# A change to a kernel

A Trainium2 kernel in raw Bass for eight cores. Each change is traced through the code before it is run; then its result is given, and at the end why.

## The inputs

From the reference program:

~~~python
D_MODEL = 1024
BATCH = 32
SEQ = 256
DEPTH = 2
DEC_BATCH = 4
DEC_SEQ = 2048
PAST_LEN = 256
GRID_W = 64
POOL_WIDTH = D_MODEL // 4
POOL_GROUPS = 4
POOL_GROUP_DIM = POOL_WIDTH // POOL_GROUPS
POOL_WINDOWS = (2, 4, 8, 16)
HY_WIDTH = D_MODEL // 4
HY_ORDER = 2
HY_DIRS = 2
HY_BANDS = 16
HY_EMB = 1 + 2 * HY_BANDS
HY_FFN = 64
HY_SHORT = 3
HY_TARGET = 1e-2
HY_FAST = 0.3
HY_SLOW = 1.5
NA_HEAD_DIM = 64
NA_WIDTH = D_MODEL // 2
NA_HEADS = NA_WIDTH // NA_HEAD_DIM
NA_MAX_KH = 8
NA_KW = 16
MIX_WIDTH = POOL_WIDTH + HY_WIDTH + NA_WIDTH
IN_WIDTH = POOL_WIDTH + (HY_ORDER + 1) * HY_WIDTH + 3 * NA_WIDTH
D_FF = 4 * D_MODEL
N_MOD = 6
NORM_EPS = 1e-6
Q_BLOCK = 128
def setup_inputs(seed: int = 0) -> dict:
    key = jax.random.key(seed)
    ks = jax.random.split(key, 32)
    f32 = jnp.float32
    D = D_MODEL
    def nrm(k, shape, scale):
        return scale * jax.random.normal(k, shape, f32)
    return {
        "x_prompt": nrm(ks[0], (BATCH, SEQ, D), 1.0),
        "x_sample": nrm(ks[1], (DEC_BATCH, DEC_SEQ, D), 1.0),
        "cache_k": nrm(ks[2], (DEC_BATCH, DEPTH, PAST_LEN, NA_HEADS, NA_HEAD_DIM), 1.0),
        "cache_v": nrm(ks[3], (DEC_BATCH, DEPTH, PAST_LEN, NA_HEADS, NA_HEAD_DIM), 1.0),
        "c": nrm(ks[4], (DEC_BATCH, D), 1.0),
        "c_ctx": nrm(ks[5], (D,), 1.0),
        "norm1_g": 1.0 + nrm(ks[6], (DEPTH, D), 0.02),
        "norm2_g": 1.0 + nrm(ks[7], (DEPTH, D), 0.02),
        "w_mod": nrm(ks[8], (DEPTH, D, N_MOD * D), 0.5 * D ** -0.5),
        "b_mod": nrm(ks[9], (DEPTH, N_MOD * D), 0.01),
        "w_in": nrm(ks[10], (DEPTH, D, IN_WIDTH), D ** -0.5),
        "pool_w": nrm(ks[11], (DEPTH, POOL_GROUPS, POOL_GROUP_DIM, POOL_GROUP_DIM), POOL_GROUP_DIM ** -0.5),
        "pool_scale": 1.0 + nrm(ks[12], (DEPTH, POOL_WIDTH), 0.1),
        "hy_conv_w": nrm(ks[13], (DEPTH, HY_SHORT, (HY_ORDER + 1) * HY_WIDTH), HY_SHORT ** -0.5),
        "hy_conv_b": nrm(ks[14], (DEPTH, (HY_ORDER + 1) * HY_WIDTH), 0.01),
        "hy_f1_w": nrm(ks[15], (DEPTH, HY_EMB, HY_FFN), 2.0 * HY_EMB ** -0.5),
        "hy_f1_b": nrm(ks[16], (DEPTH, HY_FFN), 0.1),
        "hy_f1_freq": 1.0 + nrm(ks[17], (DEPTH, HY_FFN), 0.1),
        "hy_f2_w": nrm(ks[18], (DEPTH, HY_FFN, HY_FFN), 2.0 * HY_FFN ** -0.5),
        "hy_f2_b": nrm(ks[19], (DEPTH, HY_FFN), 0.1),
        "hy_f2_freq": 1.0 + nrm(ks[20], (DEPTH, HY_FFN), 0.1),
        "hy_f3_w": nrm(ks[21], (DEPTH, HY_FFN, HY_DIRS * HY_ORDER * HY_WIDTH), HY_FFN ** -0.5),
        "hy_bias": nrm(ks[22], (DEPTH, HY_ORDER, HY_WIDTH), 0.1),
        "q_norm_g": 1.0 + nrm(ks[23], (DEPTH, NA_HEAD_DIM), 0.02),
        "k_norm_g": 1.0 + nrm(ks[24], (DEPTH, NA_HEAD_DIM), 0.02),
        "rel_bias": nrm(ks[25], (DEPTH, NA_HEADS, 2 * NA_MAX_KH - 1, 2 * NA_KW - 1), 0.1),
        "w_out": nrm(ks[26], (DEPTH, MIX_WIDTH, D), MIX_WIDTH ** -0.5),
        "w_up": nrm(ks[27], (DEPTH, D, D_FF), D ** -0.5),
        "w_down": nrm(ks[28], (DEPTH, D_FF, D), D_FF ** -0.5),
    }
~~~

## The kernel

This version passes the check below. Parts that the changes do not touch are left out, as marked.

~~~python
import numpy as np
import ml_dtypes
import concourse.bass as bass
import concourse.mybir as mybir
from concourse.bass_utils import run_bass_kernel_spmd
F32 = mybir.dt.float32
BF16 = mybir.dt.bfloat16
ALU = mybir.AluOpType
AF = mybir.ActivationFunctionType
AX = mybir.AxisListType
NPBF = ml_dtypes.bfloat16
D = 1024
# ... lines 13 to 23 left out
PL = 94
# ... lines 25 to 30 left out
class Arena:
# ... lines 32 to 37 left out
    def _alloc(self, name, shape, dt, off):
        self.n += 1
        return self.nc.alloc_sbuf_tensor_at(f"{name}_{self.n}", list(shape), dt, offset=off)
# ... lines 41 to 53 left out
    def s(self, name, shape, dt):
        t = self._alloc(name, shape, dt, self.cur)
        self.cur += self._bytes(shape, dt)
        assert self.cur <= self.TOP, f"SBUF overflow at {name}: {self.cur}"
        return t
    def reset(self, to=None):
        self.cur = self.persist if to is None else to
    def at(self, name, shape, dt, off):
        return self._alloc(name, shape, dt, off)
    def mark(self):
        return self.cur
def key_rows(j):
    return (0 if j <= 3 else 2 * j - 3), (32 if j >= 12 else 2 * j + 6)
def keys_of(i):
    return [j for j in range(16) if key_rows(j)[0] < 2 * i + 2 and key_rows(j)[1] > 2 * i]
# ... lines 69 to 71 left out
def bias_col(j):
    t = bias_table(j)
    return 64 * (sum(n for _, n in BIAS_TAB[:t]) + key_rows(j)[0] - 2 * j - BIAS_TAB[t][0])
# ... lines 75 to 80 left out
    def at(self, n):
        return self.base + n
def build_nc():
    nc = bass.Bass("TRN2", target_bir_lowering=False)
    def din(name, shape, dt=F32):
        return nc.dram_tensor(name, list(shape), dt, kind="ExternalInput").ap()
# ... lines 87 to 114 left out
    y_out = nc.dram_tensor("y", [NT, D], F32, kind="ExternalOutput").ap()
    k_out = nc.dram_tensor("kout", [2, NT, 512], F32, kind="ExternalOutput").ap()
    v_out = nc.dram_tensor("vout", [2, NT, 512], F32, kind="ExternalOutput").ap()
    khat = nc.dram_tensor("khat", [2, 2, 8, 128, 1024], F32, kind="Internal").ap()
    pe, act, dve, pool, sp = nc.tensor, nc.scalar, nc.vector, nc.gpsimd, nc.sync
    A = Arena(nc)
# ... lines 121 to 136 left out
    PRE_X = A.mark()
    xT = A.p("xT", [128, NCH, NT], F32)
    HT_OFF = A.mark()
# ... lines 140 to 175 left out
    def wsrc(src, r0, r1, c0, c1):
        return src[r0:r1, c0:c1].rearrange("(k p) c -> p k c", p=128)
    wn_ld = sig("wn_ld")
    def pool_prefetch(kind, l, hh=0):
        if kind == "pool":
            pool.dma_start(out=WN[:, :, 0:256], in_=wsrc(w_in[l], 0, D, 0, 256)).then_inc(wn_ld.h, 16)
            return 1
        if kind == "attn":
            for part in range(3):
                c0 = 1024 + part * 512 + hh * 256
                pool.dma_start(out=WN[:, :, part * 256:(part + 1) * 256],
                               in_=wsrc(w_in[l], 0, D, c0, c0 + 256)).then_inc(wn_ld.h, 16)
            return 3
        if kind == "hyena":
# ... lines 190 to 202 left out
    def prologue():
# ... lines 204 to 315 left out
        def pe_prog():
# ... lines 317 to 366 left out
            for li, (wmat, kdim, src) in enumerate(((w1, 33, zT), (w2, 128, h1))):
# ... lines 368 to 400 left out
        def act_prog():
            act.activation(out=sigm[:, :], in_=sm(C_COND, 8), func=AF.Sigmoid).then_inc(sg_done.h, 1)
            for li, dst in enumerate((h1, h2)):
# ... lines 404 to 436 left out
        def dve_prog():
            dve.memset(w2[:, :], 0.0).then_inc(w2_zero.h, 1)
            dve.wait_ge(sg_done.h, sg_done.at(1))
            dve.tensor_tensor(out=silu_c[:, :], in0=sigm[:, :], in1=sm(C_COND, 8),
                              op=ALU.mult).then_inc(silu_done.h, 1)
            for li in range(2):
                dve.tensor_tensor(out=fb[:, li:li + 1], in0=sfilt[:, 2 * li:2 * li + 1],
                                  in1=sfilt[:, 2 * li + 1:2 * li + 2], op=ALU.mult).then_inc(fb_done.h, 1)
            dve.wait_ge(fb_done.h, fb_done.at(2))
            for li in range(2):
                for b in range(4):
                    dve.wait_ge(sine_mm.h, sine_mm.at(li * 4 + b + 1))
                    dve.tensor_scalar(out=pre[:, b * 512:(b + 1) * 512], in0=SB[b % 2],
                                      scalar1=sfilt[:, 2 * li + 1:2 * li + 2], scalar2=fb[:, li:li + 1],
                                      op0=ALU.mult, op1=ALU.add).then_inc(sine_pre.h, 1)
# ... lines 452 to 454 left out
                dve.tensor_scalar(out=tmp[:, :], in0=pre[:, :], scalar1=1.0 / TWO_PI, scalar2=MAGIC,
                                  op0=ALU.mult, op1=ALU.add).then_inc(sine_dve.h, 1)
                dve.wait_ge(sine_dve.h, sine_dve.at(3 * li + 1))
                dve.tensor_scalar(out=tmp[:, :], in0=tmp[:, :], scalar1=MAGIC, scalar2=-TWO_PI,
                                  op0=ALU.subtract, op1=ALU.mult).then_inc(sine_dve.h, 1)
# ... lines 460 to 467 left out
            for l in range(2):
                for t in range(16):
                    g = l * 16 + t
                    for cb in range(2):
# ... lines 472 to 475 left out
                        dve.tensor_tensor(
                            out=kd[:, t, cb * 512:(cb + 1) * 512].rearrange("p (h c) -> p h c", h=2),
                            in0=KB[cb].rearrange("p (h c) -> p h c", h=2), in1=dcy_b,
                            op=ALU.mult).then_inc(kd_ev.h, 1)
# ... lines 480 to 486 left out
                dve.reciprocal(out=rnf[:, :], in_=rnf[:, :]).then_inc(rnf_done.h, 1)
                dve.wait_ge(rn_done.h, rn_done.at(l + 1))
                for t in range(16):
                    u1, u2 = t1[t % 2], t2[t % 2]
                    dve.tensor_tensor(out=u1[:, :], in0=kd[:, t, 0:512], in1=rn[:, 0:512],
                                      op=ALU.mult).then_inc(ad_step.h, 1)
                    dve.scalar_tensor_tensor(out=u2[:, :], in0=kd[:, t, 512:1024], scalar=sm(C_TAU0 + t),
                                             in1=rn[:, 512:1024], op0=ALU.mult,
                                             op1=ALU.mult).then_inc(ad_step.h, 1)
# ... lines 496 to 503 left out
            dve.scalar_tensor_tensor(out=modA[:, 0, 0:8], in0=modv[:, 0, 8:16], scalar=1.0,
                                     in1=sm(C_N1G, 8), op0=ALU.add, op1=ALU.mult)
            for l in range(2):
                for which, tap in enumerate((0, 2)):
                    dve.tensor_scalar(out=nw[:, l, which * 6:(which + 1) * 6],
                                      in0=sm(l * PL + C_CW + tap * 6, 6), scalar1=sm(C_FLAG), scalar2=-1.0,
                                      op0=ALU.mult, op1=ALU.mult)
# ... lines 511 to 526 left out
    def ada_scale(l, which):
        cg, cs = ((C_N1G, 8), (C_N2G, 32))[which]
        dve.wait_ge(mod_sum.h, mod_sum.base)
        dve.scalar_tensor_tensor(out=modA[:, l, which * 8:(which + 1) * 8], in0=modv[:, l, cs:cs + 8],
                                 scalar=1.0, in1=sm(l * PL + cg, 8), op0=ALU.add, op1=ALU.mult)
    mod_sum = sig("mod_sum")
    def rmsnorm(l, which):
# ... lines 534 to 551 left out
        def act_prog():
            def squares(b):
                bs = slice(b * 512, (b + 1) * 512)
# ... lines 555 to 558 left out
            for b in range(4):
                bs = slice(b * 512, (b + 1) * 512)
# ... lines 561 to 568 left out
                act.activation(out=rstd[b % 2][:, :], in_=lnv[b % 2][:, :], func=AF.Exp,
# ... lines 570 to 575 left out
        def dve_prog():
            def squares(b):
                bs = slice(b * 512, (b + 1) * 512)
                for k in range(1, 8, 2):
                    i = dve.tensor_tensor(out=hT[:, k, bs], in0=xT[:, k, bs], in1=xT[:, k, bs], op=ALU.mult)
                i.then_inc(sq_dve.h, 1)
            squares(0)
            for b in range(4):
                bs = slice(b * 512, (b + 1) * 512)
# ... lines 585 to 587 left out
                for k in range(8):
# ... lines 589 to 591 left out
                    dve.scalar_tensor_tensor(out=tmpn[n % 4][:, :], in0=xT[:, k, bs],
                                             scalar=modA[:, l, which * 8 + k:which * 8 + k + 1],
                                             in1=rstd[b % 2][:, :], op0=ALU.mult,
                                             op1=ALU.mult).then_inc(xs_done.h, 1)
# ... lines 596 to 601 left out
    def wout_load(l, wo, rows):
        for n, row0 in enumerate(rows):
# ... lines 604 to 616 left out
    def dve_wout(l, gate_col):
        for n in range(32):
            dc, b = n // 4, n % 4
            bs = slice(b * 512, (b + 1) * 512)
            dve.wait_ge(wo_mm.h, wo_mm.at(n + 1))
            dve.scalar_tensor_tensor(out=xT[:, dc, bs], in0=BANKS[n % 4],
                                     scalar=modv[:, l, gate_col + dc:gate_col + dc + 1], in1=xT[:, dc, bs],
                                     op0=ALU.mult, op1=ALU.add).then_inc(x_upd.h, 1)
    def pool_phase(l):
        A.reset()
        lo = l * PL
# ... lines 628 to 641 left out
            for g in range(4):
                gp, gl = g // 2, g % 2
                pool.dma_start(out=wblk[gl * 64:(gl + 1) * 64, gp, gl * 64:(gl + 1) * 64],
                               in_=pool_w[l, g]).then_inc(wblk_ld.h, 16)
            pool.wait_ge(up_mm.h, up_mm.at(16))
            return pool_prefetch("attn", l, 0)
        def pe_prog():
            pe.wait_ge(wn_ld.h, wn_ld.base)
            for i in range(16):
                if i >= 2:
                    ev = (up_ev0, up_ev1)[i % 2]
                    pe.wait_ge(ev.h, ev.at(i // 2))
                for k in range(8):
                    m = pe.matmul(BANKS[i % 2][:, 0:256], lhsT=hT[:, k, i * 128:(i + 1) * 128],
                                  rhs=WN[:, k, 0:256], start=(k == 0), stop=(k == 7))
                m.then_inc(up_mm.h, 1)
            pe.wait_ge(apool_ld.h, apool_ld.at(16))
            pe.wait_ge(up_ev0.h, up_ev0.at(8))
            pe.wait_ge(up_ev1.h, up_ev1.at(8))
            for n in range(16):
                b, gp, gl = n // 4, (n // 2) % 2, n % 2
                g = gp * 2 + gl
                if n >= 4:
                    ev = (band_ev0, band_ev1)[gl]
                    pe.wait_ge(ev.h, ev.at(n // 2 - 1))
                for jl in range(4):
                    j = b * 4 + jl
                    rs = [r for r in (-1, 0, 1) if 0 <= j + r < 16]
                    for r in rs:
                        m = pe.matmul(BANKS[n % 4][:, jl * 128:(jl + 1) * 128],
                                      lhsT=upool[:, j + r, gp * 128:(gp + 1) * 128],
                                      rhs=apool[:, pid_pool(j), r + 1, g, :], start=(r == rs[0]),
                                      stop=(r == rs[-1]))
                m.then_inc(band_mm.h, 1)
            pe.wait_ge(wblk_ld.h, wblk_ld.at(64))
            pe.wait_ge(band_ev0.h, band_ev0.at(8))
            pe.wait_ge(band_ev1.h, band_ev1.at(8))
            for n in range(8):
                b, gp = n // 2, n % 2
                if n >= 4:
                    pe.wait_ge(yp_ev.h, yp_ev.at(n - 3))
                pe.matmul(BANKS[n % 4], lhsT=wblk[:, gp, :], rhs=pooledT[:, gp, b * 512:(b + 1) * 512],
                          start=True, stop=True).then_inc(yp_mm.h, 1)
        def act_prog():
            for i in range(0, 16, 2):
                act.wait_ge(up_mm.h, up_mm.at(i + 1))
                act.copy(out=upool[:, i, :], in_=BANKS[0][:, 0:256]).then_inc(up_ev0.h, 1)
            for n in range(0, 16, 2):
                b, gp = n // 4, (n // 2) % 2
                act.wait_ge(band_mm.h, band_mm.at(n + 1))
                act.copy(out=pooledT[0:64, gp, b * 512:(b + 1) * 512],
                         in_=BANKS[n % 4][0:64, :]).then_inc(band_ev0.h, 1)
            for n in range(8):
                b, gp = n // 2, n % 2
                act.wait_ge(yp_mm.h, yp_mm.at(n + 1))
                act.activation(out=ypT[:, gp, b * 512:(b + 1) * 512], in_=BANKS[n % 4], func=AF.Identity,
                               scale=sm(lo + C_PSC + gp)).then_inc(yp_ev.h, 1)
        def dve_prog():
            dve.memset(wblk[:, :, :], 0.0).then_inc(wblk_zero.h, 1)
            for i in range(1, 16, 2):
                dve.wait_ge(up_mm.h, up_mm.at(i + 1))
                dve.tensor_copy(out=upool[:, i, :], in_=BANKS[1][:, 0:256]).then_inc(up_ev1.h, 1)
            for n in range(1, 16, 2):
                b, gp = n // 4, (n // 2) % 2
                dve.wait_ge(band_mm.h, band_mm.at(n + 1))
                dve.tensor_copy(out=pooledT[64:128, gp, b * 512:(b + 1) * 512],
                                in_=BANKS[n % 4][64:128, :]).then_inc(band_ev1.h, 1)
        sp_prog()
        n_wn = pool_prog()
        pe_prog()
        act_prog()
        dve_prog()
        closes(apool_ld=16, wblk_zero=1, wblk_ld=64, pup_mm=16, pup_ev0=8, pup_ev1=8, band_mm=16, band_ev0=8,
               band_ev1=8, yp_mm=8, yp_ev=8, wn_ld=16 * n_wn)
        stage_barrier()
# ... lines 717 to 722 stand in the diff
        Vaug = A.s("Vaug", [128, 16, 4, 65], BF16)
        kc_tok = A.s("kc_tok", [128, 2, 256], BF16)
        KcT = A.s("KcT", [128, 2, 256], BF16)
        Vc = A.s("Vc", [128, 2, 4, 65], BF16)
        ytok = A.s("ytok", [128, 16, 256], BF16)
        gprod = A.s("gprod", [128, 1], F32)
        gkrow = A.s("gkrow", [128, 256], F32)
        ebt_off = A.mark()
        ebt = [A.s(f"ebt{i}", [128, 60 * 64], BF16) for i in range(4)]
        markB = A.mark()
        gtmp = A.s("gtmp", [128, 2], F32)
        sq = [A.s(f"sq{i}", [128, 512], F32) for i in range(2)]
        ss = [A.s(f"ss{i}", [128, 8], F32) for i in range(2)]
        rs = [A.s(f"rs{i}", [128, 8], F32) for i in range(2)]
        knr = [A.s(f"knr{i}", [128, 256], F32) for i in range(2)]
        kn = [A.s(f"kn{i}", [128, 256], F32) for i in range(2)]
        qkb = [A.s(f"qkb{i}", [128, 512], BF16) for i in range(3)]
        vf = [A.s(f"vf{i}", [128, 256], F32) for i in range(2)]
        wmh = [A.s(f"wmh{i}", [128, 8, 256], BF16) for i in range(2)] if l == 0 else []
        wm_ld = [sig(f"wm_ld{i}") for i in range(2)]
        NHALF = 6 if l == 0 else 0
        QKB = [BANKS[3], BANKS[4], BANKS[5]]
        VB = [BANKS[0], BANKS[1]]
        QTB, KTB = psT[:, 0:256], psO[:, :].bitcast(BF16)[:, 0:256]
        def bc64(t, first, n, width):
            a_ = t[:, :]
            return bass.AP(tensor=a_.tensor, offset=a_.offset + first, ap=[[width, 128], [1, n], [0, 64]])
        ebt_ld = [sig(f"ebt_ld{i}") for i in range(4)]
        gk_ld, gt_ld, kc_ld, vc_ld = sig("gk_ld"), sig("gt_ld"), sig("kc_ld"), sig("vc_ld")
        kc_tr, kct_done, qk_mm, v_mm = sig("kc_tr"), sig("kct_done"), sig("qk_mm"), sig("v_mm")
        gprod_done, v_ev, va_done, ss_done, rs_done = (
            sig("gprod_done"), sig("v_ev"), sig("va_done"), sig("ss_done"), sig("rs_done"))
        sq_done, qkb_done, knr_done, kn_done, q_tr, k_tr, qt_done, kt_done = (
            sig("sq_done"), sig("qkb_done"), sig("knr_done"), sig("kn_done"), sig("q_tr"), sig("k_tr"),
            sig("qt_done"), sig("kt_done"))
        v_st = [sig("v_st0"), sig("v_st1")]
        k_st = [sig("k_st0"), sig("k_st1")]
        ln_ss, eb_exp = sig("ln_ss"), sig("eb_exp")
        def sp_qkv():
            sp.dma_start(out=gkrow[:, :], in_=gqk[l, :, 512:768]).then_inc(gk_ld.h, 16)
            sp.dma_start(out=gtmp[:, :], in_=gcol[l]).then_inc(gt_ld.h, 16)
            for hl in range(4):
                sp.dma_start(out=ebt[hl][:, :], in_=bias_d[l, hh * 4 + hl]).then_inc(ebt_ld[hl].h, 16)
            for i in range(16):
                ts_ = slice(i * 128, (i + 1) * 128)
                sp.wait_ge(v_ev.h, v_ev.at(i + 1))
                sp.dma_start(out=v_out[l, ts_, hh * 256:(hh + 1) * 256], in_=vf[i % 2][:, :]).then_inc(v_st[i % 2].h, 16)
                sp.wait_ge(kn_done.h, kn_done.at(i + 1))
                sp.dma_start(out=k_out[l, ts_, hh * 256:(hh + 1) * 256],
                             in_=kn[i % 2][:, :]).then_inc(k_st[i % 2].h, 16)
            for i in range(2):
                sp.wait_ge(v_st[i].h, v_st[i].at(128))
                sp.wait_ge(k_st[i].h, k_st[i].at(128))
        def pool_qkv():
            pool.dma_start(out=kc_tok[:, :, :],
                           in_=cachek[l].rearrange("(t p) c -> p t c", p=128)[:, :, hh * 256:(hh + 1) * 256]
                           ).then_inc(kc_ld.h, 16)
            pool.dma_start(out=Vc[:, :, :, :],
                           in_=cachev[l].rearrange("(t p) (h c) -> p t h c", p=128, c=65)[:, :, hh * 4:(hh + 1) * 4, :]
                           ).then_inc(vc_ld.h, 16)
            def half(q):
                c0 = 3072 + (hh * 6 + q) * 256
                if q >= 2:
                    pool.wait_ge(ada_mm.h, ada_mm.at(q - 1))
                pool.dma_start(out=wmh[q % 2][:, :, :],
                               in_=wsrc(w_mod[l], 0, D, c0, c0 + 256)).then_inc(wm_ld[q % 2].h, 16)
            for q in range(min(2, NHALF)):
                half(q)
            pool.wait_ge(gk_ld.h, gk_ld.at(16))
            for i in range(16):
                p2 = i % 2
                if i in (5, 7, 9, 11) and NHALF:
                    half((i - 1) // 2)
                pool.wait_ge(v_ev.h, v_ev.at(i + 1))
                pool.tensor_copy(out=Vaug[:, i, :, 0:64],
                                 in_=vf[p2][:, :].rearrange("p (h c) -> p h c", h=4)).then_inc(va_done.h, 1)
                pool.wait_ge(knr_done.h, knr_done.at(i + 1))
                if i >= 2:
                    pool.wait_ge(k_st[p2].h, k_st[p2].at(16 * (i // 2)))
                pool.tensor_tensor(out=kn[p2][:, :], in0=knr[p2][:, :], in1=gkrow[:, :],
                                   op=ALU.mult).then_inc(kn_done.h, 1)
        def pe_qkv():
            pe.wait_ge(kc_ld.h, kc_ld.at(16))
            for t in range(2):
                for c in range(2):
                    m = pe.transpose(out=psT[:, (t * 2 + c) * 128:(t * 2 + c + 1) * 128],
                                     in_=kc_tok[:, t, c * 128:(c + 1) * 128], identity=identb[:, :])
            m.then_inc(kc_tr.h, 1)
            pe.wait_ge(wn_ld.h, wn_ld.base)
            def mm(i):
                ts_ = slice(i * 128, (i + 1) * 128)
# ... lines 814 to 852 left out
        def act_qkv():
            act.wait_ge(kc_tr.h, kc_tr.at(1))
            act.wait_ge(gt_ld.h, gt_ld.at(16))
            for t in range(2):
                act.activation(out=KcT[:, :, t * 128:(t + 1) * 128],
                               in_=psT[:, t * 256:(t + 1) * 256].rearrange("p (c k) -> p c k", c=2),
                               func=AF.Identity, scale=gtmp[:, 0:1]).then_inc(kct_done.h, 1)
            def kt(i):
# ... lines 861 to 863 left out
                act.activation(out=KT[:, :, i * 128:(i + 1) * 128],
                               in_=KTB.rearrange("p (c t) -> p c t", c=2), func=AF.Identity,
                               scale=gprod[:, 0:1]).then_inc(kt_done.h, 1)
            for i in range(16):
# ... lines 868 to 873 left out
                if i >= 2:
                    act.wait_ge(v_st[p2].h, v_st[p2].at(16 * (i // 2)))
                    act.wait_ge(va_done.h, va_done.at(i - 1))
                act.copy(out=vf[p2][:, :], in_=VB[p2][:, 0:256]).then_inc(v_ev.h, 1)
                if i >= 2:
                    kt(i - 2)
                act.wait_ge(ss_done.h, ss_done.at(i + 1))
                if i >= 2:
                    act.wait_ge(knr_done.h, knr_done.at(i - 1))
                act.activation(out=rs[p2][:, :], in_=ss[p2][:, :], func=AF.Ln, scale=1.0 / 64.0,
                               bias=eps_ap).then_inc(ln_ss.h, 1)
                act.wait_ge(ln_ss.h, ln_ss.at(i + 1))
                act.activation(out=rs[p2][:, :], in_=rs[p2][:, :], func=AF.Exp,
                               scale=-0.5).then_inc(rs_done.h, 1)
                hl, part = i // 4, i % 4
                if part == 0:
                    act.wait_ge(ebt_ld[hl].h, ebt_ld[hl].at(16))
                act.activation(out=ebt[hl][:, part * 960:(part + 1) * 960],
                               in_=ebt[hl][:, part * 960:(part + 1) * 960], func=AF.Exp).then_inc(eb_exp.h, 1)
            kt(14)
            kt(15)
        def dve_qkv():
            dve.memset(Vaug[:, :, :, 64:65], 1.0)
            dve.wait_ge(gt_ld.h, gt_ld.at(16))
            dve.tensor_tensor(out=gprod[:, :], in0=gtmp[:, 0:1], in1=gtmp[:, 1:2],
                              op=ALU.mult).then_inc(gprod_done.h, 1)
            def qt(i):
                dve.wait_ge(q_tr.h, q_tr.at(i + 1))
                dve.tensor_copy(out=QT[:, :, i * 128:(i + 1) * 128],
                                in_=QTB.rearrange("p (c t) -> p c t", c=2)).then_inc(qt_done.h, 1)
            for i in range(16):
                p2 = i % 2
                dve.wait_ge(sq_done.h, sq_done.at(i + 1))
                if i >= 2:
                    dve.wait_ge(rs_done.h, rs_done.at(i - 1))
                dve.tensor_reduce(out=ss[p2][:, :], in_=sq[p2][:, :].rearrange("p (h c) -> p h c", h=8),
                                  axis=AX.X, op=ALU.add).then_inc(ss_done.h, 1)
                if i >= 2:
                    qt(i - 2)
                dve.wait_ge(rs_done.h, rs_done.at(i + 1))
                if i >= 3:
                    dve.wait_ge(k_tr.h, k_tr.at(i - 2))
                dve.tensor_tensor(out=qkb[i % 3][:, :].rearrange("p (h c) -> p h c", h=8),
                                  in0=QKB[i % 3].rearrange("p (h c) -> p h c", h=8),
                                  in1=bc64(rs[p2], 0, 8, 8), op=ALU.mult).then_inc(qkb_done.h, 1)
                if i >= 2:
                    dve.wait_ge(kn_done.h, kn_done.at(i - 1))
                dve.tensor_tensor(out=knr[p2][:, :].rearrange("p (h c) -> p h c", h=4),
                                  in0=QKB[i % 3][:, 256:512].rearrange("p (h c) -> p h c", h=4),
                                  in1=bc64(rs[p2], 4, 4, 8), op=ALU.mult).then_inc(knr_done.h, 1)
            qt(14)
            qt(15)
            if NHALF:
                dve.wait_ge(ada_mm.h, ada_mm.at(NHALF))
                ada_rest(l, 24 + hh * 12, 36 + hh * 12)
                if hh == 1:
                    ada_scale(l, 1)
        sp_qkv()
        pool_qkv()
        pe_qkv()
        act_qkv()
        dve_qkv()
        pe.wait_ge(vc_ld.h, vc_ld.at(16))
        closes(ebt_ld0=16, ebt_ld1=16, ebt_ld2=16, ebt_ld3=16, gk_ld=16, gt_ld=16, kc_ld=16, vc_ld=16, kc_tr=1,
               kct_done=2, qk_mm=16, v_mm=16, gprod_done=1, v_ev=16, va_done=16, ss_done=16, rs_done=16,
               sq_done=16, qkb_done=16, knr_done=16, kn_done=16, q_tr=16, k_tr=16, qt_done=16, kt_done=16,
               v_st0=128, v_st1=128, k_st0=128, k_st1=128, ln_ss=16, eb_exp=16, ada_mm=NHALF)
        for s_ in wm_ld:
            s_.base += 16 * (NHALF // 2)
        stage_barrier()
        A.reset(markB)
        n_wn = pool_prefetch("attn", l, 1) if hh == 0 else pool_prefetch("hyena", l)
        wn_ld.base += 16 * n_wn
        if hh == 0:
# ... lines 948 to 1055 stand in the diff
        closes(sc_mm=80, sc_exp=80, bm_done=64, pv_mm=64, rcp_done=16, yt_done=16)
        stage_barrier()
        A.reset(markB)
        ynaT = A.s("ynaT", [128, 2, NT], BF16) if hh == 0 else kept
        y_tr, y_ev0, y_ev1 = sig("y_tr"), sig("y_ev0"), sig("y_ev1")
        def pe_out():
            for i in range(16):
                if i >= 1:
                    ev = (y_ev0, y_ev1)[(i - 1) % 2]
                    pe.wait_ge(ev.h, ev.at((i - 1) // 2 + 1))
                for c in range(2):
                    m = pe.transpose(out=psT[:, c * 128:(c + 1) * 128], in_=ytok[:, i, c * 128:(c + 1) * 128],
                                     identity=identb[:, :])
                m.then_inc(y_tr.h, 1)
            if hh == 0:
                pe.wait_ge(y_ev0.h, y_ev0.at(8))
                pe.wait_ge(y_ev1.h, y_ev1.at(8))
                pe_wout((ypT, ynaT), wo)
        def act_out():
            for i in range(0, 16, 2):
                act.wait_ge(y_tr.h, y_tr.at(i + 1))
                act.copy(out=ynaT[:, :, i * 128:(i + 1) * 128],
                         in_=psT[:, 0:256].rearrange("p (c t) -> p c t", c=2)).then_inc(y_ev0.h, 1)
        def dve_out():
            for i in range(1, 16, 2):
                dve.wait_ge(y_tr.h, y_tr.at(i + 1))
                dve.tensor_copy(out=ynaT[:, :, i * 128:(i + 1) * 128],
                                in_=psT[:, 0:256].rearrange("p (c t) -> p c t", c=2)).then_inc(y_ev1.h, 1)
            if hh == 0:
                dve_wout(l, 16)
        pe_out()
        act_out()
        dve_out()
        closes(y_tr=16, y_ev0=8, y_ev1=8)
        if hh == 0:
            closes(wo_mm=32, x_upd=32)
        stage_barrier()
        return ynaT
    def hyena_phase(l, ynaT):
        A.reset()
        A.s("kept", [128, 2, NT], BF16)
        lo = l * PL
        x1T = A.s("x1T", [128, 2, NT], BF16)
        x2T = A.s("x2T", [128, 2, NT], BF16)
        vT = A.s("vT", [128, 2, NT], BF16)
        tab = A.s("tab", [128, 2, 8, 1024], BF16)
        tab_ld = sig("tab_ld")
        tab_ld.base += 32
        sp.dma_start(out=tab[:, 0, :, :], in_=tab_d[0].rearrange("p (a m) -> p a m", a=8)).then_inc(tab_ld.h, 16)
        sp.dma_start(out=tab[:, 1, :, :], in_=tab_d[1].rearrange("p (a m) -> p a m", a=8)).then_inc(tab_ld.h, 16)
        mark = A.mark()
        ust = [A.s(f"ust{i}", [128, NT], F32) for i in range(2)]
        acc = [A.s(f"acc{i}", [128, NT], F32) for i in range(2)]
        dsts = [x1T, x1T, x2T, x2T, vT, vT]
        hu_mm, hu_ev, cv_step, cv_done = sig("hu_mm"), sig("hu_ev"), sig("cv_step"), sig("cv_done")
        def pe_proj():
            pe.wait_ge(wn_ld.h, wn_ld.base)
            for n in range(24):
                fc, b = n // 4, n % 4
                if n >= 2:
                    pe.wait_ge(hu_ev.h, hu_ev.at(2 * (n - 1)))
                for k in range(8):
                    m = pe.matmul(BANKS[b % 2], lhsT=WN[:, k, fc * 128:(fc + 1) * 128],
                                  rhs=hT[:, k, b * 512:(b + 1) * 512], start=(k == 0), stop=(k == 7))
                m.then_inc(hu_mm.h, 1)
        def act_proj():
            for n in range(24):
                fc, b = n // 4, n % 4
                bs = slice(b * 512, (b + 1) * 512)
                if fc >= 2 and b == 0:
                    act.wait_ge(cv_done.h, cv_done.at(fc - 1))
                act.wait_ge(hu_mm.h, hu_mm.at(n + 1))
                act.copy(out=ust[fc % 2][:, bs], in_=BANKS[b % 2]).then_inc(hu_ev.h, 1)
                act.activation(out=acc[fc % 2][:, bs], in_=BANKS[b % 2], func=AF.Identity,
                               scale=sm(lo + C_CW + 6 + fc), bias=sm(lo + C_CB + fc)).then_inc(hu_ev.h, 1)
        def dve_proj():
            for fc in range(6):
# ... lines 1133 to 1139 left out
                dve.scalar_tensor_tensor(out=a[:, 1:NT], in0=u[:, 0:NT - 1], scalar=sm(lo + C_CW + fc),
                                         in1=a[:, 1:NT], op0=ALU.mult, op1=ALU.add).then_inc(cv_step.h, 1)
                dve.wait_ge(cv_step.h, cv_step.at(3 * fc + 1))
                dve.scalar_tensor_tensor(out=a_hi, in0=u_lo, scalar=nw[:, l, fc:fc + 1], in1=a_hi, op0=ALU.mult,
                                         op1=ALU.add).then_inc(cv_step.h, 1)
                dve.scalar_tensor_tensor(out=a_lo, in0=u_hi, scalar=nw[:, l, 6 + fc:7 + fc], in1=a_lo,
                                         op0=ALU.mult, op1=ALU.add).then_inc(cv_step.h, 1)
                dve.wait_ge(cv_step.h, cv_step.at(3 * fc + 3))
                dve.scalar_tensor_tensor(out=dst[:, fc % 2, 0:NT - 1], in0=u[:, 1:NT],
                                         scalar=sm(lo + C_CW + 12 + fc), in1=a[:, 0:NT - 1], op0=ALU.mult,
# ... lines 1150 to 1156 left out
        A.reset(mark)
# ... lines 1158 to 1170 left out
        u_off = A.mark()
# ... lines 1172 to 1219 left out
        def pe_fft():
# ... lines 1221 to 1264 left out
            for o in range(2):
# ... lines 1266 to 1282 left out
                for kind, j in TAIL:
                    if kind == "e":
# ... lines 1285 to 1303 left out
        def dve_fft():
            def gate_sum(o, par, n):
# ... lines 1306 to 1308 left out
                dve.scalar_tensor_tensor(out=gst[n % 2][:, :], in0=every_other(vT, cc, tb * 1024 + par),
                                         scalar=sm(lo + C_HB + o * 2 + cc), in1=bank, op0=ALU.mult,
                                         op1=ALU.add).then_inc(gst_done.h, 1)
            for o in range(2):
# ... lines 1313 to 1317 left out
                for j in range(8):
# ... lines 1319 to 1336 left out
                    dve.tensor_tensor(out=uk[:, :, :, :], in0=xpm[:, :, :, :], in1=twice(0),
                                      op=ALU.mult).then_inc(u_done.h, 1)
                    dve.wait_ge(u_done.h, u_done.at(n + 1))
                    dve.tensor_tensor(out=xpm[:, :, :, :], in0=xpm[:, :, :, :], in1=twice(1),
                                      op=ALU.mult).then_inc(uv_done.h, 1)
# ... lines 1342 to 1357 left out
                for n in range(4):
# ... lines 1359 to 1365 left out
                    dve.tensor_tensor(out=every_other(dst, cc, tb * 1024 + 1), in0=gst[n % 2][:, :],
                                      in1=every_other(gate, cc, tb * 1024 + 1), op=ALU.mult).then_inc(zo_new.h, 1)
            dve_wout(l, 16)
        def pool_fft():
            for o in range(2):
# ... lines 1371 to 1381 left out
                for n in range(4):
                    cc, tb = n // 2, n % 2
                    pool.wait_ge(gst_done.h, gst_done.at(o * 8 + n + 1))
                    pool.tensor_tensor(out=every_other(dst, cc, tb * 1024), in0=gst[n % 2][:, :],
                                       in1=every_other(gate, cc, tb * 1024), op=ALU.mult).then_inc(ze_new.h, 1)
# ... lines 1387 to 1401 left out
    def mlp_phase(l):
# ... lines 1403 to 1412 left out
        loads = [(fg, kind, hf) for fg in range(4) for kind in ("up", "dn") for hf in range(2)][1:]
        nth = {key: n for n, key in enumerate(loads)}
        def last_use(fg, kind, hf):
            s = up_mm if kind == "up" else dn_mm
            return s.h, s.at(fg * 32 + hf * 16 + 16)
        def pool_prog():
            def load(n):
                fg, kind, hf = loads[n]
                if n >= 4:
                    h, v = last_use(*loads[n - 4])
                    pool.wait_ge(h, v)
                src = (wsrc(w_up[l], 0, D, fg * 1024 + hf * 512, fg * 1024 + hf * 512 + 512) if kind == "up" else
                       wsrc(w_down[l], fg * 1024, (fg + 1) * 1024, hf * 512, hf * 512 + 512))
                pool.dma_start(out=ring[n % 4][:, :, :], in_=src).then_inc(wr_ld[n % 4].h, 16)
            def square(fg, n):
# ... lines 1428 to 1432 left out
                pool.tensor_tensor(out=actv[:, fc, b * 512:(b + 1) * 512], in0=rl[g % 2][:, :],
                                   in1=rl[g % 2][:, :], op=ALU.mult).then_inc(sq_done.h, 1)
# ... lines 1435 to 1441 left out
            for fg in range(4):
                for _ in range(3 if fg == 0 else 4):
# ... lines 1444 to 1455 left out
        def pe_prog():
            def tile(fg, kind, hf):
                n = nth[fg, kind, hf]
# ... lines 1459 to 1505 left out
        def dve_prog():
            for fg in range(4):
                for n in range(32):
                    dc, b = n // 4, n % 4
                    bs = slice(b * 512, (b + 1) * 512)
                    dve.wait_ge(dn_mm.h, dn_mm.at(fg * 32 + n + 1))
                    dve.scalar_tensor_tensor(out=xT[:, dc, bs], in0=BANKS[n % 4],
                                             scalar=modv[:, l, 40 + dc:41 + dc], in1=xT[:, dc, bs], op0=ALU.mult,
# ... lines 1514 to 1612 left out
def _pool_consts(L, nblk):
# ... lines 1614 to 1616 left out
    for g, wd in enumerate((2, 4, 8, 16)):
        lo = np.clip(tl - wd // 2, 0, L - 1)
        hi = np.clip(tl + (wd - 1 - wd // 2), 0, L - 1)
        M1 = np.zeros((L, L), np.float64)
        for t_ in range(L):
            M1[t_, lo[t_]:hi[t_] + 1] = 1.0 / (hi[t_] - lo[t_] + 1)
# ... lines 1623 to 1626 left out
        for pat, j in enumerate((0, 2, 3, 15)):
            for ri, r in enumerate((-1, 0, 1)):
# ... lines 1629 to 1632 left out
def _bias_bank(rel_bias, sample):
    out = np.full((2, 8, 128, 60 * 64), np.nan, np.float32)
    for j in range(16):
        lo, hi = key_rows(j)
        k = j * 128 + np.arange(128)
        q = np.arange(lo * 64, hi * 64)
# ... lines 1639 to 1649 left out
        c0 = bias_col(j)
        old = out[:, :, :, c0:c0 + q.size]
        assert np.all(np.isnan(old) | (old == vals))
        out[:, :, :, c0:c0 + q.size] = vals
# ... lines 1654 to 1658 left out
def _consts(sample):
    key = ("c", sample)
    if key not in _CACHE:
        L, nblk = (2048, 1) if sample else (256, 8)
        zT, dec, wn, tau0 = _hyena_consts(L, nblk)
        _CACHE[key] = dict(_dft_tables(L, nblk), zT=zT, decay=dec, wn=wn, tau0=tau0, apool=_pool_consts(L, nblk))
    return _CACHE[key]
def _get_nc():
    key = "nc"
    if key not in _CACHE:
        _CACHE[key] = build_nc()
    return _CACHE[key]
def make_in_maps(inp):
# ... lines 1672 to 1693 left out
    for core in range(8):
# ... lines 1695 to 1698 left out
        for l in range(2):
            lo = l * PL
            small[:, lo + C_N1G:lo + C_N1G + 8] = _colvec(g["norm1_g"][l])
            small[:, lo + C_N2G:lo + C_N2G + 8] = _colvec(g["norm2_g"][l])
            small[:, lo + C_BMOD:lo + C_BMOD + 48] = _colvec(g["b_mod"][l])
            small[:, lo + C_PSC:lo + C_PSC + 2] = _colvec(g["pool_scale"][l])
            for tap in range(3):
                small[:, lo + C_CW + tap * 6:lo + C_CW + tap * 6 + 6] = _colvec(g["hy_conv_w"][l, tap])
            small[:, lo + C_CB:lo + C_CB + 6] = _colvec(g["hy_conv_b"][l])
            for o in range(2):
                small[:, lo + C_HB + o * 2:lo + C_HB + o * 2 + 2] = _colvec(g["hy_bias"][l, o])
# ... lines 1710 to 1750 left out
~~~

## The check

Each version is built for the chip and then run in the instruction-level simulator with its race detector on. The run must end, and the outputs must be finite and agree with the reference within bounds. A version can fail by a data race, a semaphore race, a deadlock, NaN or inf, wrong values, a read of memory that it has not written, or a refusal by the build. The simulator fills memory that was never written with NaN and refuses most reads of bytes that still belong to an earlier tile. The race detector takes semaphore waits and drains, with what follows from them, as order. Queue order serves between TensorE's matmuls and transposes, except in the row-tile case below; on another engine it does not order a compute instruction's write after an earlier compute instruction's read, whatever the distance. It also counts as data races, when nothing orders them, two engines on one PSUM bank and 32-partition quadrant, reads included; two matmuls from different row tiles of one tiling mode into one bank and quadrant; and two Pool instructions in which different Q7 cores both read or both write the same 16 partitions, the cores being counted from each operand's start partition. A wait on an engine's compute instruction covers its earlier compute instructions. Most reads of SBUF or PSUM bytes last written under another tensor's name are refused, padding included.

## Change 1, to the kernel above

~~~diff
--- before.py
+++ after.py
@@ -717,6 +717,7 @@
         return ypT
     def attn_phase(l, hh, ypT):
         A.reset()
+        kept_off = A.mark()
         kept = A.s("kept", [128, 2, NT], BF16)
         QT = A.s("QT", [128, 2, NT], BF16)
         KT = A.s("KT", [128, 2, NT], BF16)
@@ -948,108 +949,115 @@
             wo = A.at("wo", [128, 4, D], BF16, ebt_off)
             pool.wait_ge(sig("bm_done").h, sig("bm_done").at(32))
             wout_load(l, wo, (0, 512))
-        NPT, PAD, LAG = 8, 64, 2
-        PT = [A.s(f"PT{i}", [128, PAD + 768], BF16) for i in range(NPT)]
-        PTc = [A.s(f"PTc{i}", [128, 2, 512], BF16) for i in range(3)]
+        NPT, PAD, LAG = 6, 64, 1
+        PT = [[A.s(f"PT{h}_{i}", [128, PAD + 768], BF16) for i in range(NPT)] for h in range(2)]
+        PTc = [[A.at(f"PTc{h}_{i}", [128, 2, 512], BF16, kept_off + (2 * h + i) * 2048) for i in range(2)]
+               for h in range(2)]
         rcp = [A.s(f"rcp{i}", [128, 4], F32) for i in range(2)]
         psS = [psS0[:, :], psS1[:, :], psG[:, :]]
         psOs = [psO[:, :], psT[:, :].bitcast(F32)]
         sc_mm, sc_exp, bm_done, pv_mm, rcp_done, yt_done = (
             sig("sc_mm"), sig("sc_exp"), sig("bm_done"), sig("pv_mm"), sig("rcp_done"), sig("yt_done"))
         STEPS = [("ctx", u // 5) if u % 5 == 0 else ("key", u - 1 - u // 5) for u in range(20)]
-        step_of = {kind_n: s for s, kind_n in enumerate(STEPS)}
         last_key = [keys_of(i)[-1] for i in range(16)]
         last_use = [key_rows(j)[1] // 2 - 1 for j in range(16)]
-        def head(hl):
-            return hl // 2, slice((hl % 2) * 64, (hl % 2 + 1) * 64)
-        def values_at(s):
-            if not LAG <= s < 80 + LAG:
+        def step_no(hl, kind_n):
+            return (hl // 2 * 20 + STEPS.index(kind_n)) * 2 + hl % 2
+        def key_no(hl, j):
+            return (hl // 2 * 16 + j) * 2 + hl % 2
+        def values_at(m):
+            if not LAG <= m < 40 + LAG:
                 return []
-            hl, (kind, j) = (s - LAG) // 20, STEPS[(s - LAG) % 20]
-            return [(hl, i) for i in range(16) if kind == "key" and last_key[i] == j]
+            p, (kind, j) = (m - LAG) // 20, STEPS[(m - LAG) % 20]
+            return [(2 * p + h, i) for i in range(16) if kind == "key" and last_key[i] == j for h in range(2)]
+        VALUES = [v for m in range(40 + LAG) for v in values_at(m)]
+        OUTS = [(hl, i // 4) for hl, i in VALUES if i % 4 == 3]
         def pe_core():
-            def scores(s):
-                hl, (kind, j) = s // 20, STEPS[s % 20]
-                c, pr = head(hl)
-                if s >= 3:
-                    pe.wait_ge(sc_exp.h, sc_exp.at(s - 2))
-                if kind == "ctx":
-                    for t in range(2):
-                        m = pe.matmul(psS[s % 3][:, t * 512:(t + 1) * 512], lhsT=KcT[pr, c, t * 128:(t + 1) * 128],
-                                      rhs=QT[pr, c, j * 512:(j + 1) * 512], start=True, stop=True)
-                else:
-                    lo, hi = key_rows(j)
-                    n = (hi - lo) * 64
-                    for c0 in range(0, n, 512):
-                        c1 = min(n, c0 + 512)
-                        m = pe.matmul(psS[s % 3][:, c0:c1], lhsT=KT[pr, c, j * 128:(j + 1) * 128],
-                                      rhs=QT[pr, c, lo * 64 + c0:lo * 64 + c1], start=True, stop=True)
-                m.then_inc(sc_mm.h, 1)
+            def pair(m):
+                p, (kind, j) = m // 20, STEPS[m % 20]
+                if m >= 1:
+                    pe.wait_ge(sc_exp.h, sc_exp.at(max(1, 2 * m - 1)))
+                lo, hi = (8 * j, 8 * j + 8) if kind == "ctx" else key_rows(j)
+                n = (hi - lo) * 64
+                parts = [(t, 0, 512) for t in range(2)] if kind == "ctx" else [
+                    (0, c0, min(n, c0 + 512)) for c0 in range(0, n, 512)]
+                for t, c0, c1 in parts:
+                    for h in range(2):
+                        pr = slice(h * 64, (h + 1) * 64)
+                        lhsT = KcT[pr, p, t * 128:(t + 1) * 128] if kind == "ctx" else KT[pr, p, j * 128:(j + 1) * 128]
+                        m_ = pe.matmul(psS[(2 * m + h) % 3][:, t * 512 + c0:t * 512 + c1], lhsT=lhsT,
+                                       rhs=QT[pr, p, lo * 64 + c0:lo * 64 + c1], start=True, stop=True)
+                        if (t, c0, c1) == parts[-1]:
+                            m_.then_inc(sc_mm.h, 1)
             def values(hl, i):
-                u = hl * 4 + i // 4
-                pe.wait_ge(bm_done.h, bm_done.at(hl * 16 + last_key[i] + 1))
+                h, b = hl % 2, i // 4
+                pe.wait_ge(bm_done.h, bm_done.at(key_no(hl, last_key[i]) + 1))
                 if i % 4 == 0:
-                    pe.wait_ge(sc_exp.h, sc_exp.at(hl * 20 + step_of["ctx", i // 4] + 1))
-                    if u >= 2:
-                        pe.wait_ge(yt_done.h, yt_done.at(u - 1))
-                out = psOs[u % 2][:, (i % 4) * 65:(i % 4 + 1) * 65]
+                    pe.wait_ge(sc_exp.h, sc_exp.at(step_no(hl, ("ctx", b)) + 1))
+                    before = [n for n, (g, _) in enumerate(OUTS) if g % 2 == h and n < OUTS.index((hl, b))]
+                    if before:
+                        pe.wait_ge(yt_done.h, yt_done.at(before[-1] + 1))
+                out = psOs[h][:, (i % 4) * 65:(i % 4 + 1) * 65]
                 for n, j in enumerate(keys_of(i)):
                     c0 = PAD + 128 * i - 64 * key_rows(j)[0]
-                    pe.matmul(out, lhsT=PT[(hl * 16 + j) % NPT][:, c0:c0 + 128], rhs=Vaug[:, j, hl, :],
+                    pe.matmul(out, lhsT=PT[h][j % NPT][:, c0:c0 + 128], rhs=Vaug[:, j, hl, :],
                               start=(n == 0), stop=False)
                 for t in range(2):
-                    m = pe.matmul(out, lhsT=PTc[u % 3][:, t, (i % 4) * 128:(i % 4 + 1) * 128], rhs=Vc[:, t, hl, :],
-                                  start=False, stop=(t == 1))
+                    m = pe.matmul(out, lhsT=PTc[h][b % 2][:, t, (i % 4) * 128:(i % 4 + 1) * 128],
+                                  rhs=Vc[:, t, hl, :], start=False, stop=(t == 1))
                 m.then_inc(pv_mm.h, 1)
-            scores(0)
-            scores(1)
-            for s in range(80 + LAG):
-                if s + 2 < 80:
-                    scores(s + 2)
-                for hl, i in values_at(s):
+            pair(0)
+            for m in range(40 + LAG):
+                if m + 1 < 40:
+                    pair(m + 1)
+                for hl, i in values_at(m):
                     values(hl, i)
         def act_core():
             for s in range(80):
-                hl, (kind, j) = s // 20, STEPS[s % 20]
+                m, h = s // 2, s % 2
+                hl, (kind, j) = m // 20 * 2 + h, STEPS[m % 20]
                 act.wait_ge(sc_mm.h, sc_mm.at(s + 1))
                 if kind == "ctx":
-                    u = hl * 4 + j
-                    if u >= 3:
-                        act.wait_ge(pv_mm.h, pv_mm.at((u - 2) * 4))
-                    act.activation(out=PTc[u % 3][:, :, :], in_=psS[s % 3].rearrange("p (t q) -> p t q", t=2),
+                    held = (hl, j - 2) if j >= 2 else (hl - 2, j + 2)
+                    if held in OUTS:
+                        act.wait_ge(pv_mm.h, pv_mm.at(VALUES.index((held[0], 4 * held[1] + 3)) + 1))
+                    act.activation(out=PTc[h][j % 2][:, :, :], in_=psS[s % 3].rearrange("p (t q) -> p t q", t=2),
                                    func=AF.Exp, scale=0.125).then_inc(sc_exp.h, 1)
                 else:
-                    g = hl * 16 + j
                     n = (key_rows(j)[1] - key_rows(j)[0]) * 64
-                    if g >= NPT:
-                        g_ = g - NPT
-                        act.wait_ge(pv_mm.h, pv_mm.at(g_ // 16 * 16 + last_use[g_ % 16] + 1))
-                    act.activation(out=PT[g % NPT][:, PAD:PAD + n], in_=psS[s % 3][:, 0:n], func=AF.Exp,
+                    if j >= NPT:
+                        held = (hl, j - NPT)
+                    else:
+                        held = (hl - 2, max(k for k in range(16) if k % NPT == j))
+                    if held[0] >= 0:
+                        act.wait_ge(pv_mm.h, pv_mm.at(VALUES.index((held[0], last_use[held[1]])) + 1))
+                    act.activation(out=PT[h][j % NPT][:, PAD:PAD + n], in_=psS[s % 3][:, 0:n], func=AF.Exp,
                                    scale=0.125).then_inc(sc_exp.h, 1)
         def dve_core():
-            for t in PT:
-                dve.memset(t[:, 0:PAD], 0.0)
-            def out(u):
-                o = psOs[u % 2][:, 0:260].rearrange("p (i c) -> p i c", c=65)
-                hl, i0 = u // 4, u % 4 * 4
-                dve.wait_ge(pv_mm.h, pv_mm.at(u * 4 + 4))
-                dve.reciprocal(out=rcp[u % 2][:, :].rearrange("p (i c) -> p i c", c=1),
+            for h in range(2):
+                for t in PT[h]:
+                    dve.memset(t[:, 0:PAD], 0.0)
+            def out(hl, b):
+                h, n = hl % 2, OUTS.index((hl, b))
+                o = psOs[h][:, 0:260].rearrange("p (i c) -> p i c", c=65)
+                dve.wait_ge(pv_mm.h, pv_mm.at(VALUES.index((hl, 4 * b + 3)) + 1))
+                dve.reciprocal(out=rcp[h][:, :].rearrange("p (i c) -> p i c", c=1),
                                in_=o[:, :, 64:65]).then_inc(rcp_done.h, 1)
-                dve.wait_ge(rcp_done.h, rcp_done.at(u + 1))
-                dve.tensor_tensor(out=ytok[:, i0:i0 + 4, hl * 64:(hl + 1) * 64], in0=o[:, :, 0:64],
-                                  in1=bc64(rcp[u % 2], 0, 4, 4), op=ALU.mult).then_inc(yt_done.h, 1)
-            for s in range(80 + LAG):
-                if s < 80:
-                    hl, (kind, j) = s // 20, STEPS[s % 20]
-                    if kind == "key":
+                dve.wait_ge(rcp_done.h, rcp_done.at(n + 1))
+                dve.tensor_tensor(out=ytok[:, 4 * b:4 * b + 4, hl * 64:(hl + 1) * 64], in0=o[:, :, 0:64],
+                                  in1=bc64(rcp[h], 0, 4, 4), op=ALU.mult).then_inc(yt_done.h, 1)
+            for m in range(40 + LAG):
+                for h in range(2):
+                    if m < 40 and STEPS[m % 20][0] == "key":
+                        hl, j = m // 20 * 2 + h, STEPS[m % 20][1]
                         n = (key_rows(j)[1] - key_rows(j)[0]) * 64
-                        p = PT[(hl * 16 + j) % NPT][:, PAD:PAD + n]
-                        dve.wait_ge(sc_exp.h, sc_exp.at(s + 1))
+                        p = PT[h][j % NPT][:, PAD:PAD + n]
+                        dve.wait_ge(sc_exp.h, sc_exp.at(2 * m + h + 1))
                         dve.tensor_tensor(out=p, in0=p, in1=ebt[hl][:, bias_col(j):bias_col(j) + n],
                                           op=ALU.mult).then_inc(bm_done.h, 1)
-                for hl, i in values_at(s):
+                for hl, i in values_at(m):
                     if i % 4 == 3:
-                        out(hl * 4 + i // 4)
+                        out(hl, i // 4)
         pe_core()
         act_core()
         dve_core()
~~~

### Trace

1. The diff, hunk by hunk.
 - `kept_off = A.mark()` records the offset at which `kept` (128 x 2 x 2048 BF16, 8192 bytes per partition) is placed.
 - `PT` goes from 8 tiles to 2 x 6; `PTc` goes from three `A.s` tiles to four `A.at` tiles at `kept_off + (2 * h + i) * 2048`.
 - `pair(m)` interleaves two heads on row halves 0-63 and 64-127, over `psS[(2*m+h)%3]`, with `sc_exp` and `sc_mm`.
 - `values` uses `psOs[h]`, `bm_done`, `yt_done` and `pv_mm`, ordered by `VALUES` and `OUTS`.
 - `act_core` has new waits on `pv_mm`; `dve_core` is reindexed and `rcp[h]` replaces `rcp[u % 2]`.

2. Space. Before: 8 x 1664 + 3 x 2048 = 19456 bytes after `markB`. After: 12 x 1664 = 19968. Growth is 512 bytes. For l = 0 the earlier use of that region is already larger (`wmh` 8192, `sq` 4096, `knr`, `kn` and `vf` 2048 each, `qkb` 3072), so the new sum fits under a size already accepted.

3. Score banks. Can `pair(m)` overwrite a bank still being read, or collide across row tiles? Pair m writes steps 2m and 2m+1, whose buffers were last used by steps 2m-3 and 2m-2. The wait is `sc_exp.at(max(1, 2 * m - 1))`, so exps 0 to 2m-2 are done. For m=1, step 3 reuses step 0's buffer and the count is 1; for m=39, the count 77 covers step 76. The two row tiles of one pair go to different `psS` buffers, and older tiles on a buffer are ordered through ACT.

4. Can the `sc_mm` increment of head 1 meet head 0's wait? The Trainium skill's TensorE page states that MATMULs start and end in program order, so count s+1 belongs to step s. The last part of h=0 is issued before that of h=1. Closed.

5. Key windows. `key_rows` gives `last_key[i]` = max(3, min(15, i+2)) and first key max(0, min(12, i-2)). `last_use[j]` is j+2, capped at 15. With six slots, key 6 replaces key 0, last used by i=2, whose last key is 4. `held` = (hl, 0) leads to `VALUES.index((hl, 2)) + 1`, so ACT waits for that reader.

6. Does that wait deadlock? PE issues `pair(m+1)` before `values_at(m)`, and `values_at(m)` serves step m-1. `pair(m+1)` needs exp 2m, so exp at pair m may need values only up to `values_at(m-1)`. Steps are ctx 0 at 0, keys 0-3 at 1-4, ctx 1 at 5, keys 4-7 at 6-9, and so on.
 - Key 6 at m=8 needs i=2, last key 4 at step 6, served at 7: equal to m-1.
 - Key 15 at m=19 needs key 9's last use i=11, key 13 at step 17, served at 18.
 - Second head pair, key 0 at m=21: slot 0 held key 12, last use i=15, served at 20.
 - ctx 2 at m=10 needs i=3 (key 5, step 7, served at 8); ctx 0 at m=20 needs i=11, served at 18; ctx 1 at m=25 needs i=15, served at 20.
 All are satisfiable.

7. `bm_done` order: DVE multiplies by m, then h, giving count `key_no` + 1. The hh=0 line `pool.wait_ge(sig("bm_done").h, sig("bm_done").at(32))` guards `wo` (8192 bytes at `ebt_off`, over `ebt[0]` and part of `ebt[1]`, 7680 each). Count 32 is heads 0 and 1 complete, as needed. Totals 80, 80, 64, 64, 16, 16 match `closes`.

8. Output banks. `values` at i%4==0 waits for the previous `yt_done` of the same parity in `OUTS`, so DVE has finished with `psOs[h]` before PE restarts it. Within a bank each i is a complete group, so `start` clears only bits of finished groups, which is what the PSUM page of the Trainium skill requires. The `rcp[h]` rewrite follows `pv_mm`, which follows that `yt_done`, so its write after read is ordered too.

9. `PT` reads: c0 = 64 + 128i - 64*lo. For i=j-2 and lo=2j-3 it is 0, inside the zeroed pad; for i=j+2 it ends at 640 = 64 + 576. The widest n, j=3, is 768 and fits 832. The memsets precede `bm_done` on DVE, so the wait covers them.

10. `PTc` placement. Are the bytes of `kept` free during the core? For hh=1, `ynaT = ... kept` is written whole after `stage_barrier()`, under its own name, so `PTc` beneath it earlier is harmless. For hh=0, `ynaT` is a fresh tile at `markB` and `kept` is never written in the kernel before the change. Yet it is reserved there.

11. What lives there at hh=0? `pe_wout((ypT, ynaT), wo)` reads `ypT` after the core, in hh=0. `pool_phase` opens with `A.reset()` and returns `ypT`; `attn_phase` opens with `A.reset()` again and lays `kept`, `QT`, `KT`, `Vaug` from the same base. `ypT` is indexed `[:, gp, b * 512:...]`, gp 0-1, b 0-3: the 2 x 2048 shape of `kept`. Its allocation is among the left-out lines.

12. `ypT` must survive QKV and the core. An arena tile from the same base would be overwritten by `QT` onward unless it sits exactly in the first slot, the one reserved but unwritten in hh=0. `hyena_phase` uses the same idiom: `A.s("kept", ...)` reserves the slot so that the passed-in `ynaT` survives. So the printed lines point to `ypT` being the data that `kept` protects.

13. Consequence, l=0 hh=0: `act.activation(out=PTc[h][j % 2]...)` fills all four `PTc` tiles, 8192 bytes, covering the slot. Then `pe_wout` reads `ypT`, whose bytes were last written under the `PTc` names. That read is refused; ordering is not at issue, as a `stage_barrier()` lies between.

14. Weighing. The scheduling of slots, banks and counts closes everywhere. The one fault is the reuse of `kept` in hh=0, on every schedule, if `ypT` lies there as its survival across `attn_phase`'s `A.reset()` indicates; a separate placement in the hidden lines is the remaining doubt. The forecast is a refused read of another tile's bytes in the first output projection.

Verdict before the run: it reads memory that it has not written, or goes out of bounds (chance of passing: 20 in 100).

### Result

The version read memory that it had not written, or went out of bounds.

~~~text
RuntimeError: Attempt to read data for sbuf tensor ypT_59_2646 (id: 64) accessed memory that's potentially conflicting with
  - PTc0_0_109_4237 (line 40, 
~~~

## Trying a fix

Step 13 found it: `PTc0_0_109_4237` is the tile at `kept_off`, over `ypT_59_2646` (id 64). The message is cut after "line 40,". Only `hh == 0` needs other bytes; `WN`, likely BF16, supplies them without arena growth once its prefetch follows the core. At `hh == 1`, `kept` remains sound.

~~~diff
--- before.py
+++ after.py
@@ -944,6 +944,6 @@
         stage_barrier()
         A.reset(markB)
-        n_wn = pool_prefetch("attn", l, 1) if hh == 0 else pool_prefetch("hyena", l)
-        wn_ld.base += 16 * n_wn
+        if hh == 1:
+            wn_ld.base += 16 * pool_prefetch("hyena", l)
         if hh == 0:
             wo = A.at("wo", [128, 4, D], BF16, ebt_off)
@@ -952,6 +952,9 @@
         NPT, PAD, LAG = 6, 64, 1
         PT = [[A.s(f"PT{h}_{i}", [128, PAD + 768], BF16) for i in range(NPT)] for h in range(2)]
-        PTc = [[A.at(f"PTc{h}_{i}", [128, 2, 512], BF16, kept_off + (2 * h + i) * 2048) for i in range(2)]
-               for h in range(2)]
+        if hh == 0:
+            PTc = [[WN[:, 4 * h + 2 * i:4 * h + 2 * i + 2, 0:512] for i in range(2)] for h in range(2)]
+        else:
+            PTc = [[A.at(f"PTc{h}_{i}", [128, 2, 512], BF16, kept_off + (2 * h + i) * 2048) for i in range(2)]
+                   for h in range(2)]
         rcp = [A.s(f"rcp{i}", [128, 4], F32) for i in range(2)]
         psS = [psS0[:, :], psS1[:, :], psG[:, :]]
@@ -1064,4 +1067,6 @@
         closes(sc_mm=80, sc_exp=80, bm_done=64, pv_mm=64, rcp_done=16, yt_done=16)
         stage_barrier()
+        if hh == 0:
+            wn_ld.base += 16 * pool_prefetch("attn", l, 1)
         A.reset(markB)
         ynaT = A.s("ynaT", [128, 2, NT], BF16) if hh == 0 else kept
~~~

The four views cover disjoint row pairs of `WN`, and the barriers separate them from the QKV reads before the core and the prefetch after it. `ypT` stays intact, no arena total grows, and the `wn_ld` count is unchanged. The risks are the left-out declaration of `WN`, the prefetch crossing a different barrier, and a fault hidden later in the schedule. Slots and waits recount cleanly, so a pass is likely. Chance of passing: 86 in 100.

The patched version passed the check.

The run confirms that `ypT` survives and that `WN` can hold the four views at `hh == 0`; its dtype was a guess at a left-out line, as "likely" said. The patch cures the fault, but was not run on a chip. It gives up the overlap of the `hh == 0` prefetch with the core; interleaving, slots and `hh == 1` placement stay. No other printed place needs mending, and no hunk was tested alone.

## Why change 1 failed

The check's own rule decides: most reads of SBUF or PSUM bytes last written under another tensor's name are refused. Before the change nothing wrote the reserved `kept` at `hh == 0`, so `ypT` stayed intact until `pe_wout((ypT, ynaT), wo)`, likely the refused read.

A chip would be harmed too (not run): the code overwrites live `ypT`, so the output projection would multiply exponentials in its place.

The trace in hindsight. The forecast was right. Steps 10 to 13 decided it. Steps 11 and 12 inferred where `ypT` lies from its shape and the `hyena_phase` idiom, the allocation being left out; the message confirms the overlap and settles the doubt in step 14 about "a separate placement in the hidden lines". The patched version passes with the bank, slot and count scheduling of the change untouched, which agrees with steps 3 to 9 there.

Step 5 is false in "`last_use[j]` is j+2, capped at 15": for j = 12, `key_rows` ends at 32, so `last_use` is 15, not 14. Step 6 uses the right value for key 12, so nothing else changes. These recounted numbers hold: 19456 and 19968 bytes, exp count 77 at m = 39, and the waits at m = 8, 19, 21, 10, 20 and 25.

To carry over. When a change places new tiles over a reserved but apparently unwritten arena slot, check whether an earlier phase returned a tensor at those same bytes that is still read later, on every branch that runs the code.
